# Decoder block: RWKV and attention mixers, 32-expert MoE, gated per-layer input

A Trainium2 kernel in Tile, and a series of changes to it. Each change is traced through the code, then its result is given.

The first part runs as small units in the sequence given by `ORDER`: projections, the RWKV scan, attention, gates and `w_out`, with fp32 weights split into a high and a low F32R part. `pump()` loads weight parts in the order of `keys` whenever `slots["st"]` holds a free slot, and `used`, `low` and `wout` give slots back. The second part loops over 32 experts: one-hot matmuls gather up to 64 tokens, `m1`, `swiglu` and `m2` compute the expert, and a scatter adds the result to `acc`. The tail finishes expert `Z`, applies the gated per-layer input and the final norm, and stores by DMA. Tile orders the engines through the tiles they share, and a new tile of a tag waits until the slot's earlier tile is released.

## The inputs

The reference program's inputs, by name, type and shape:

~~~text
x: float32 [1, 256, 1024]
p: float32 [1, 1, 256, 256]
mix_norm_g: float32 [1, 1024]
w_in: float32 [1, 1024, 5376]
rwkv_mu: float32 [1, 1792]
rwkv_w0: float32 [1, 512]
rwkv_w_up: float32 [1, 64, 512]
rwkv_a0: float32 [1, 512]
rwkv_a_up: float32 [1, 64, 512]
rwkv_g_up: float32 [1, 128, 512]
rwkv_k_k: float32 [1, 512]
rwkv_k_a: float32 [1, 512]
rwkv_r_k: float32 [1, 8, 64]
rwkv_lnx_w: float32 [1, 512]
rwkv_lnx_b: float32 [1, 512]
w_out_a: float32 [1, 512, 1024]
w_out_b: float32 [1, 512, 1024]
w_out: float32 [1, 1024, 1024]
ffn_norm_g: float32 [1, 1024]
router_w: float32 [1, 1024, 32]
router_b: float32 [1, 32]
exp_w1: float32 [1, 32, 1024, 2048]
exp_b1: float32 [1, 32, 2048]
exp_w2: float32 [1, 32, 1024, 1024]
exp_b2: float32 [1, 32, 1024]
ple_norm_g: float32 [1, 1024]
ple_gate_w: float32 [1, 1024, 1024]
ple_proj_w: float32 [1, 256, 1024]
final_norm_g: float32 [1024]
~~~

## The kernel

This version passes the check below. Parts that the changes do not touch are left out, as marked.

~~~python
import math
from contextlib import ExitStack
import concourse.bass as bass
import concourse.tile as tile
from concourse import mybir
from concourse.bass import ds
from concourse._compat import with_exitstack
F32 = mybir.dt.float32
F32R = mybir.dt.float32r
I32 = mybir.dt.int32
U32 = mybir.dt.uint32
AF = mybir.ActivationFunctionType
OP = mybir.AluOpType
AX = mybir.AxisListType
PSUM = bass.MemoryType.PSUM
P = 128
D = 1024
KT = 8
S = 256
TB = 2
NE = 32
TOPK = 4
CAP = 64
SBW = 512
GN_EPS = 64e-5
RMS_EPS = 1e-5
CDEC = math.exp(-0.5)
NREF = 1
NX = NE
WARM = (4, 1, 1)
OVF_AT = 3
B2_AT = 9
PLE_AT = 27
ENG = {'Bb0': 'G', 'T500': 'A', 'TT100': 'V', 'Kt0': 'G', 'E5': 'V', 'T511': 'V', 'Bb1': 'G', 'TT510': 'V', 'km1': 'G', 'km0': 'G', 'vt': 'A', 'E0': 'A', 'T301': 'V', 'TT110': 'V', 'T611': 'V', 'E4': 'V', 'TT401': 'V', 'TT311': 'A', 'Ba1': 'V', 'TT201': 'A', 'E1': 'A', 'T311': 'V', 'T310': 'V', 'T211': 'V', 'T501': 'A', 'T400': 'V', 'T200': 'V', 'Ba0': 'G', 'Kt1': 'G', 'T610': 'A', 'T100': 'V', 'T201': 'A', 'TT310': 'V', 'TT500': 'A', 'TT601': 'A', 'T601': 'V', 'TT411': 'A', 'T210': 'A', 'T101': 'A', 'ARb1': 'G', 'T410': 'V', 'T110': 'A', 'TT610': 'A', 'TT611': 'A', 'TT211': 'V', 'T510': 'V', 'TT501': 'A', 'TT200': 'A', 'TT111': 'A', 'bk': 'A', 'TT410': 'A', 'TT600': 'A', 'T600': 'V', 'TT400': 'A', 'TT301': 'V', 'E2': 'V', 'E3': 'A', 'TT101': 'A', 'TT511': 'A', 'TT300': 'V', 'T300': 'A', 'TT210': 'V', 'T111': 'V', 'T401': 'V', 'T411': 'A', 'Dm200': 'V', 'Dpg00': 'G', 'Dp200': 'V', 'Dm111': 'V', 'Dp211': 'V', 'Dpg10': 'V', 'Dm121': 'V', 'Dm210': 'V', 'Dpg11': 'G', 'Dm110': 'G', 'Dm131': 'V', 'Dpg01': 'G', 'Dp201': 'G', 'Dm130': 'V', 'Xm00': 'V', 'Xm11': 'G', 'al20': 'V', 'al01': 'V', 'al30': 'G', 'al21': 'V', 'al11': 'V', 'al00': 'G', 'al31': 'G', 'al10': 'V', 'TT000': 'A', 'Xm10': 'G', 'TT011': 'V', 'TT010': 'V', 'Xm01': 'G', 'T010': 'V', 'T001': 'V', 'T000': 'V', 'ARb0': 'G', 'Bcu7': 'G'}
ORDER = """
S12 D12 M12.0 M12.1 M12.2 M12.3 pc S8 S9 C0 M8.0 M8.1 C1 D8
M8.2 M8.3 L12.0 D9 L12.1 L8.1 W0 M9.0 M9.1 S6 L8.0 M9.2 D6 W1
W1e M9.3 L9.0 M6.0 L9.1 M6.1 W0e M6.2 S7 D7 A1 M6.3 sc1 A0
sc0 A1e L6.0 kn A0e S10 kp0 G0 kne G1 kp1 sc2 G0e D10
L6.1 M7.0 M7.1 kT M7.2 kb1 sc3 M7.3 S11 Lm1 Lm0 M10.0 M10.1 D11
G1e M10.2 km1 L7.1 Dk1 Di1 svx kb0 M10.3 kkn0 Dp0 Ba0 km0 Di0
L7.0 ARa0 sv kkn1 Bb0 Ba1 M11.0 M11.1 M11.2 Dk0 S13 L10.0 C2 Kt0
# ... lines 43 to 53 left out
M1.1 M1.2 E4 lt510 sp0 sp1 M1.3 E1 S5 lx611 ch0 lt601 D5 M3.0
R0 M3.1 M5.0 M5.1 M5.2 M5.3 D3 U0 cu0 M3.2 M3.3 ch1 ce0 S17
E3 cu1 ce1 lx610 F0 lt610 av0 ae0 av1 ae1 V0 S18 qk2 qk3
E5 lt611 Z1 M17.0 qe2 qe3 sp2 sp3 Y0 ch2 M17.1 cu2 ch3 Gp0
R1 cu3 D17 U1 M17.2 ce2 ce3 M17.3 F1 av2 ae2 av3 ae3 S19
V1 Gp1 qk5 qk4 Gp2 qe4 qe5 sp4 sp5 Y1 E17 M18.0 gn1 D19
M19.0 gn0 D18 ch4 M19.1 M19.2 M19.3 cu4 ch5 M18.1 M18.2 S20 GAR cu5
ce4 ce5 M18.3 E18 gv av4 ae4 av5 ae5 qk6 qk7 M20.0 qe6 sp6
ch6 cu6 qe7 D20 M20.1 M20.2 sp7 gT Sa1 M20.3 Gp3 ch7 gw Sa0
Da1 ce6 cu7 ce7 E19 gb1 Da0 av6 ae6 av7 ae7 go1 E20 oa0
gb0 oae0 oa1 go0 Sb0 oa3 oae1 oa2 oae3 Db0 Sb1 X Q0 ob1
me1 oae2 mh1 Db1 ob0 me0 Q1 q0 ob3 me3 mh0 mh3 ml0 ob2
me2 mh2 ml1 ml2 ml3 w00 Q2 q1 w01 we0 q2 Q3 rw w10
w11 we1 q3 C8 b1T wt0 b1e w20 wu0 wx0 w21 we2 w30 w31
we3 wx1 wt1 wx2 wt2 wt3 ws0 ws1 ws2 wu2 wu1 lg0 lg1 lg2
wu3 lg3 ws3 wx3
"""
@with_exitstack
def tile_decoder_block(
    ctx: ExitStack,
    tc: tile.TileContext,
    x, p, mix_norm_g, w_in, rwkv_mu, rwkv_w0, rwkv_w_up, rwkv_a0, rwkv_a_up,
    rwkv_g_up, rwkv_k_k, rwkv_k_a, rwkv_r_k, rwkv_lnx_w, rwkv_lnx_b,
    w_out_a, w_out_b, w_out, ffn_norm_g, router_w, router_b,
    exp_w1, exp_b1, exp_w2, exp_b2, ple_norm_g, ple_gate_w, ple_proj_w,
    final_norm_g, out,
):
    nc = tc.nc
    V, A, G, PE = nc.vector, nc.scalar, nc.gpsimd, nc.tensor
# ... lines 83 to 86 left out
    cst = ctx.enter_context(tc.tile_pool(name="cst", bufs=1))
    stream = ctx.enter_context(tc.tile_pool(name="stream", bufs=2))
    small = ctx.enter_context(tc.tile_pool(name="small", bufs=2))
# ... lines 90 to 92 left out
    def act(dst, src, fn, **kw):
        if fn in (AF.Exp, AF.Ln):
            if tables[0] != "ln exp":
                A.preload_act_table_set("natural_log_exp_and_others")
            tables[0] = "ln exp"
        elif fn in (AF.Sigmoid, AF.Tanh):
            tables[0] = None
        A.activation(dst, src, fn, **kw)
    def mm(o, l, r, start, stop):
        PE.matmul(o, l, r, start=start, stop=stop)
    pro = ExitStack()
    gpool = pro.enter_context(tc.tile_pool(name="gpool", bufs=1, side="right"))
    apB_cm = ExitStack()
    apB = apB_cm.enter_context(tc.tile_pool(name="apB", bufs=1, side="right"))
    slot_p = ctx.enter_context(tc.tile_pool(name="slot_p", bufs=1))
    apool_cm = ExitStack()
    ap_ = apool_cm.enter_context(tc.tile_pool(name="apool", bufs=1))
    tiles, holder, banks, slabs = {}, {}, {}, {}
    SLAB = {"e1": "p0", "e3": "p0", "e9": "p1", "e14": "p1", "e13": "p2", "e10": "p2", "e2": "p3", "e5": "p3"}
    def slab_half(tag, shape, dtype):
        sl, need = SLAB[tag], (F32R if dtype == F32R else F32)
        if sl not in slabs or slabs[sl].dtype != need:
            slabs[sl] = slot_p.tile([P, 2048], need, tag=sl, name="slab" + sl)
# ... lines 116 to 123 left out
    def new(name, tag, shape, dtype=F32, pool=None, bufs=1):
        if tag in SLAB:
            t = slab_half(tag, shape, dtype)
        else:
            t = (pool or ap_).tile(shape, dtype, tag=tag, name=name.replace(".", "_"), bufs=bufs)
# ... lines 129 to 132 left out
    def T(name):
        t, h, bufs = tiles[name]
        assert name in h[-bufs:], "stale " + name
        return t
# ... lines 137 to 142 left out
    d0 = ap_.tile([P, P], F32, tag="az0", name="d0")
    G.iota(d0, pattern=[[1, P]], base=0, channel_multiplier=-1,
           allow_small_or_imprecise_dtypes=True)
    ident = cst.tile([P, P], F32, name="ident")
    V.tensor_scalar(ident, d0, 0.0, None, op0=OP.is_equal)
    nhalf = cst.tile([P, 16], F32, name="nhalf")
    V.memset(nhalf, -0.5)
# ... lines 150 to 161 left out
    for e in range(NX):
        w1p = [("w1", e, 0, k) for k in range(KT)]
        w2p = [("w2", e - 1, 0, kk) for kk in range(4)] if e else []
        if e == PLE_AT:
# ... lines 166 to 171 left out
    def source(k):
# ... lines 173 to 187 left out
        return gwv[:, 2 * hh:2 * hh + 2, :]
    slots = {"st": [], "wh": [], "wl": []}
    parts, nload = {}, [0]
    def add_slots(kind, pool, *names):
        slots[kind] += [(pool, n) for n in names]
    def slot_tile(kind, dtype):
        sl = slots[kind].pop(0)
        return sl[0].tile([P, 2048], dtype, tag=sl[1], name=sl[1], bufs=1), sl
    def pump():
        while slots["st"] and nload[0] < len(keys):
            k = keys[nload[0]]
            nload[0] += 1
            st, sl = slot_tile("st", F32)
            if k[0] == "po":
                parts[k] = {"st": (st, sl)}
                continue
            src = source(k)
            if len(src.shape) == 4:
                dst = st.rearrange("q (h i c) -> q h i c", h=2, i=2)
                for h in range(2):
                    nc.sync.dma_start(dst[:, h], src[:, h])
            else:
                nc.sync.dma_start(st.rearrange("q (a b) -> q a b", b=src.shape[2]), src)
            parts[k] = {"st": (st, sl), "b": src.shape[2]}
    def high(k):
        assert slots["wh"], "no wh"
        d = parts[k]
        d["wh"] = slot_tile("wh", F32R)
        act(d["wh"][0], d["st"][0], AF.Copy)
    def low(k, eng=None):
        assert slots["wl"], "no wl"
        d = parts[k]
        d["wl"] = slot_tile("wl", F32R)
        (eng or V).tensor_tensor(d["wl"][0], d["st"][0], d["wh"][0].bitcast(F32), op=OP.subtract)
        slots["st"].append(d["st"][1])
        pump()
    def w_part(k, i):
        d = parts[k]
        return d[("wh", "wl")[i]][0].rearrange("q (a b) -> q a b", b=d["b"])
    def w_of(k):
        return w_part(k, 0), w_part(k, 1)
    def used(k):
        d = parts.pop(k)
        if "wh" not in d:
            slots["st"].append(d["st"][1])
            pump()
            return
        slots["wh"].append(d["wh"][1])
        slots["wl"].append(d["wl"][1])
    def spare(shape, dtype):
        assert nload[0] == len(keys)
        pool, tag = slots["st"].pop(0)
        return pool.tile(shape, dtype, tag=tag, name="sp_" + tag, bufs=1)
    pps_cm = ExitStack()
    pps = pps_cm.enter_context(tc.tile_pool(name="pps", bufs=2, space=PSUM))
    def bank(tag, bufs):
        return pps.tile([P, 512], F32, tag=tag, name=tag, bufs=bufs)
    def rstd_of(ss, n, scale, eps, tag):
        ms = small.tile([P, n], F32, tag=tag + "m", name=tag + "m")
        V.tensor_scalar(ms, ss, scale, eps, op0=OP.mult, op1=OP.add)
        r = small.tile([P, n], F32, tag=tag + "r", name=tag + "r")
        G.tensor_tensor(r, ms, nhalf[:, 0:n], op=OP.pow)
        return r
    def col(key, i=0, n=1):
        return pc[:, COL[key] + i:COL[key] + i + n]
    def z_T(k, ps):
        for part in range(4):
            w = w_part(k, part // 2)
            for i in range(2) if k == keys[0] and part < 2 else (part % 2,):
                o = ps[:, i * 256:(i + 1) * 256]
                for kt in range(KT):
                    wt = w[:, kt, i * P:(i + 1) * P]
                    if part > 1:
                        mm(o, wt, hTH[:, kt, :], False, part == 3 and kt == KT - 1)
                    elif k == keys[0]:
                        mm(o, wt, (hTH, hTL)[part][:, kt, :], part + kt + i == 0, False)
# ... lines 264 to 267 left out
    def z_tok(k, ps):
        for part in range(4):
# ... lines 270 to 272 left out
            ts_ = slice(tb * P, (tb + 1) * P)
            for kt in range(KT):
                if part > 1:
                    mm(o, hTH[:, kt, ts_], w[:, kt, :], False, part == 3 and kt == KT - 1)
# ... lines 277 to 279 left out
            yield
    def flat(t):
        return t.rearrange("q a b -> q (a b)")
    def newb(name, tag):
        return new(name, tag, [P, 512], pool=pps, bufs={"z": 2, "r": 2, "t": 4}[tag])
    def copy(key, dst, src):
        if ENG.get(key, "A") == "A":
            act(dst, src, AF.Copy)
        else:
            V.tensor_copy(dst, src)
    def q3(ps):
        return ps.rearrange("q (a b) -> q a b", b=P)
    units, done = {}, set()
    def unit(name, needs=""):
        def reg(fn):
            units[name] = (fn, needs.split())
            return fn
        return reg
# ... lines 298 to 307 left out
    COL = {}
    def put_rows(key, ap, n):
        COL[key] = row[0]
        nc.sync.dma_start(prow[row[0]:row[0] + n, :], ap.rearrange("(n q) -> n q", q=P))
        row[0] += n
# ... lines 313 to 322 left out
    NROW = row[0]
    assert NROW == 58
    pc0 = cst.tile([P, 8], F32, name="pc0")
    pc = cst.tile([P, NROW], F32, name="pc")
# ... lines 327 to 329 left out
    hTH = ap_.tile([P, KT, S], F32R, tag="hTH", name="hTH")
    hTL = ap_.tile([P, KT, S], F32R, tag="hTL", name="hTL")
    junk = [new(f"junk{tb}", f"e{tb + 1}", [P, D]) for tb in range(TB)]
    ps_n = [newb(f"psn{i}", "t") for i in range(4)]
    def rows_T(tb):
        V.tensor_scalar(junk[tb], x_sb[:, tb, :], rs0[tb], None, op0=OP.mult)
        for kt in range(KT):
            PE.transpose(ps_n[kt // 2][:, (kt % 2) * 256 + tb * P:(kt % 2) * 256 + (tb + 1) * P],
                         junk[tb][:, kt * P:(kt + 1) * P], ident)
    rs0 = []
    for tb in range(TB):
        ss = small.tile([P, 1], F32, tag="nss", name="nss")
# ... lines 342 to 354 left out
    omu = ap_.tile([P, 14], F32, tag="omu", name="omu")
    oka = ap_.tile([P, 4], F32, tag="oka", name="oka")
# ... lines 357 to 368 left out
    def e4(name, tag):
        return new(name, tag, [P, 4, S])
    def half(t, c):
        return t[:, 2 * c:2 * c + 2, :]
    def col_slice(h):
        return slice(h * 64, (h + 1) * 64)
# ... lines 375 to 387 left out
    def lerp(z, dst, m, i):
        pv = T(z)[:, i * 256:(i + 1) * 256]
        act(dst, pv, AF.Copy, scale=omu[:, m + i:m + i + 1])
        V.scalar_tensor_tensor(dst[:, 1:S], pv[:, 0:S - 1], col("mu", m + i), dst[:, 1:S],
                               op0=OP.mult, op1=OP.add)
    onesr = cst.tile([P, P], F32R, name="onesr")
    tri_ge = ap_.tile([P, P], F32R, tag="tri_ge", name="tri_ge")
    mask2 = new("mask2", "mask2", [P, 2, P])
    blk = ap_.tile([P, P], F32, tag="blk", name="blk")
    lvl = new("lvl", "lvl", [P, 7, P])
    hsel = ap_.tile([64, 512], F32R, tag="hsel", name="hsel")
# ... lines 399 to 417 left out
    def _():
        for i in range(2):
            V.tensor_scalar(mask2[:, i, :], d0, 0.0, None, op0=(OP.is_gt if i == 0 else OP.is_ge))
# ... lines 421 to 427 left out
    def _():
        for l in range(1, 7):
            V.tensor_scalar(lvl[:, l, :], T("xg"), float(2 ** l), None, op0=OP.is_ge)
    @unit("C5", "C4")
    def _():
        V.tensor_tensor(lvl[:, 1:6, :], lvl[:, 1:6, :], lvl[:, 2:7, :], op=OP.subtract)
    @unit("C6", "C5")
    def _():
        V.tensor_tensor(lvl[:, 1:7, :], lvl[:, 1:7, :], ident.unsqueeze(1).to_broadcast([P, 6, P]), op=OP.add)
    @unit("C7")
    def _():
        V.tensor_scalar(tri_ge, d0, 0.0, None, op0=OP.is_le)
    lo = new("lo", "e8", [P, 2, S])
    @unit("L12.0", "M12.3 pc")
    def _():
        lerp("z12", lo[:, 0, :], 12, 0)
        act(lo[0:64, 0, :], lo[0:64, 0, :], AF.Tanh)
    @unit("L12.1", "M12.3 pc")
    def _():
        lerp("z12", lo[:, 1, :], 12, 1)
        act(lo[:, 1, :], lo[:, 1, :], AF.Sigmoid)
# ... lines 449 to 495 left out
    def blocks(t):
        return t.rearrange("q j (b t) -> q (j b) t", t=P)
# ... lines 498 to 512 left out
    svx = small.tile([P, 4], F32, tag="svx", name="svx", bufs=1)
    sv = small.tile([P, 4], F32, tag="sv", name="sv", bufs=1)
    @unit("svx", "Lm0 Lm1")
    def _():
        V.tensor_tensor(svx, T("Lm")[:, :, P - 1], T("Ls")[:, :, P + 63], op=OP.add)
    def expo(name, tag, src, scale, c):
        if name not in tiles:
            e4(name, tag)
        act(half(T(name), c), half(T(src), c), AF.Exp, scale=scale)
# ... lines 522 to 526 left out
    def _():
        act(sv, svx, AF.Exp, scale=-CDEC)
# ... lines 529 to 536 left out
    def _():
        ssk = new("ssk", "hs", [P, 16], pool=small)
        V.tensor_scalar(ssk, T("kn")[:, 0:16], 1e-24, None, op0=OP.max)
        G.tensor_tensor(ssk, ssk, nhalf, op=OP.pow)
    def heads_T(src, name, tag):
# ... lines 542 to 547 left out
        sT = small.tile([64, S], F32R, tag="sT", name="sT", bufs=1)
# ... lines 549 to 551 left out
    def heads_bcast(sT, ps, c):
        for i in range(2):
            j = 2 * c + i
            mm(ps[:, i * 256:(i + 1) * 256], hsel[:, j * P:(j + 1) * P], sT, True, True)
    @unit("kT", "kne C1")
    def _():
        tiles["kT"] = heads_T(T("ssk"), "kTp", "tH")
    def kb(c):
        heads_bcast(tiles["kT"], newb(f"kb{c}", "r"), c)
# ... lines 561 to 572 left out
    def tt(eng, o, a, b):
        (G if ENG.get(eng, "V") == "G" else V).tensor_tensor(o, a, b, op=OP.mult)
    def ar():
        if "AR" not in tiles:
            new("AR", "AR", [P, 4, 2, S], pool=slot_p)
        return T("AR")
    def ar0(c):
        V.scalar_tensor_tensor(half(ar(), c)[:, :, 0, :], half(T("kkn"), c), -1.0, half(T("Dp"), c),
                               op0=OP.mult, op1=OP.mult)
# ... lines 582 to 593 left out
    yaH = apB.tile([P, 4, S], F32R, tag="yaH", name="yaH")
    yaL = apB.tile([P, 4, S], F32R, tag="yaL", name="yaL")
# ... lines 596 to 626 left out
    V_ALL = ["L10.0", "L10.1", "L11.0", "L11.1"]
# ... lines 628 to 632 left out
    def rk_(c):
        for j in (2 * c, 2 * c + 1):
            V.scalar_tensor_tensor(T("r")[:, j, :], T("r")[:, j, :], col("rk", j), T("kp")[:, j, :],
                                   op0=OP.mult, op1=OP.mult)
    def bonus(c):
        ps = newb(f"bo{c}", "t")
        for i in range(2):
            mm(ps[:, i * 256:(i + 1) * 256], blk, T("r")[:, 2 * c + i, :], True, True)
    def bonus_out(c):
        bv = T("bv") if "bv" in tiles else e4("bv", "e12")
        V.tensor_tensor(flat(half(bv, c)), T(f"bo{c}"), flat(half(T("v"), c)), op=OP.mult)
    def bonus_lb(c):
        for j in (2 * c, 2 * c + 1):
            V.scalar_tensor_tensor(T("bv")[:, j, :], T("bv")[:, j, :], col("lb", j), T("g")[:, j, :],
                                   op0=OP.add, op1=OP.mult)
    def g_lw(c):
        for j in (2 * c, 2 * c + 1):
            act(T("g")[:, j, :], T("g")[:, j, :], AF.Copy, scale=col("lw", j))
# ... lines 651 to 656 left out
    def tname(tb, h):
        return T(f"T{tb}")[:, h, :]
# ... lines 659 to 674 left out
    def lev_t(l, tb, hf):
# ... lines 676 to 682 left out
        X = T(f"X{tb}")[:, hs, :]
# ... lines 684 to 788 left out
    def _():
        V.tensor_tensor(T("yc"), T("yc"), T("g"), op=OP.mult)
    @unit("gT", "gv kT")
    def _():
        tiles["gT"] = heads_T(T("vv"), "gTp", "mask2")
    def gb(c):
        heads_bcast(tiles["gT"], newb(f"gb{c}", "t"), c)
# ... lines 796 to 809 left out
    def gate_out(k):
        i = len(gates)
        gt = new(f"gate{i}", f"gate{i}" if i < 4 else f"gm0_{i - 4}", [P, 2, S], pool=gpool)
        gates[("a", k - 13) if k < 17 else ("b", k - 17)] = gt
        act(flat(gt), T(f"z{k}"), AF.Sigmoid)
    for k in range(13, 21):
        units[f"E{k}"] = ((lambda k=k: gate_out(k)), [f"M{k}.3"])
    def qkv_out(k):
        t = new(f"q{k}", f"qkv{k // 2}", [P, 2, S], bufs=2)
        copy(f"E{k}", flat(t), T(f"z{k}"))
    for k in range(6):
        units[f"E{k}"] = ((lambda k=k: qkv_out(k)), [f"M{k}.3"])
    def diag(t):
        return t.rearrange("q a (c b) -> q a c b", b=P)[:, :, 0:3:2, :]
    def strictly_causal(t):
        d = t.rearrange("q (c b) -> q c b", b=P)[:, 0:3:2, :]
        G.affine_select(d, d, pattern=[[0, 2], [1, P]], compare_op=OP.is_gt, fill=0.0, base=0, channel_multiplier=-1)
    def att_bank(name, tag):
        return newb(name, {"r": "t", "t": "r"}[tag] if ENG.get("B" + name) == "G" else tag)
# ... lines 829 to 838 left out
    def att_qk_out(h):
        ps = T(f"qk{h}")
        act(T(f"at{h}"), ps[:, 0:384], AF.Abs, scale=0.125)
        V.tensor_scalar(T(f"az{h}"), ps[:, 0:384], 0.125, None, op0=OP.mult)
# ... lines 843 to 888 left out
    def out_mm(w, c2, ps, yH, yL):
        wh, wl = w
        for i in range(2):
            o = ps[:, i * 256:(i + 1) * 256]
            cs = slice((2 * c2 + i) * P, (2 * c2 + i + 1) * P)
            for j in range(4):
                mm(o, wh[:, j, cs], yH(j), j == 0, False)
                mm(o, wh[:, j, cs], yL(j), False, False)
                mm(o, wl[:, j, cs], yH(j), False, j == 3)
        return ps
    halves = set()
    def out_done(k):
        if k in halves:
            used(k)
        halves.add(k)
    def out_a(c):
        out_mm(w_of(f"a{c // 2}"), c % 2, newb(f"oa{c}", "z"), lambda j: yaH[:, j, :], lambda j: yaL[:, j, :])
        out_done(f"a{c // 2}")
    def out_a_e(c):
        gt = gates["a", c]
        V.tensor_tensor(flat(gt), flat(gt), T(f"oa{c}"), op=OP.mult)
    for c in range(4):
        units[f"oa{c}"] = ((lambda c=c: out_a(c)), [f"Da{c // 2}"] + [f"ae{j}" for j in range(8)])
        units[f"oae{c}"] = ((lambda c=c: out_a_e(c)), [f"oa{c}", f"E{13 + c}"])
    mH, mL = {}, {}
    def out_b(c):
        out_mm(w_of(f"b{c // 2}"), c % 2, newb(f"ob{c}", "z"),
               lambda j: yb[j // 2][:, j % 2, :], lambda j: yb[2 + j // 2][:, j % 2, :])
        out_done(f"b{c // 2}")
    def merge(c):
        ga, gb = gates["a", c], gates["b", c]
        V.tensor_tensor(flat(gb), flat(gb), T(f"ob{c}"), op=OP.mult)
        (G if ENG.get(f"me{c}", "G") == "G" else V).tensor_tensor(ga, ga, gb, op=OP.add)
    def merge_h(c):
        mH[c] = new(f"mH{c}", f"gm1_{2 * c}", [P, 2, S], F32R, pool=gpool)
        act(mH[c], gates["a", c], AF.Copy)
    def merge_l(c):
        mL[c] = new(f"mL{c}", f"gm1_{2 * c + 1}", [P, 2, S], F32R, pool=gpool)
        V.tensor_tensor(mL[c], gates["a", c], mH[c].bitcast(F32), op=OP.subtract)
# ... lines 928 to 933 left out
    def more_slots(tag):
        add_slots("st", slot_p, tag)
        pump()
        for t, o in SLAB.items():
            if o == tag:
# ... lines 939 to 943 left out
    def _():
        apool_cm.close()
        apB_cm.close()
        ex = sec["ex"] = ctx.enter_context(tc.tile_pool(name="ex", bufs=1, reuse_waits="tile"))
        st2 = ctx.enter_context(tc.tile_pool(name="st2", bufs=1, reuse_waits="tile"))
        add_slots("wh", st2, "wh2")
        acc = sec["acc"] = ex.tile([P, TB, D], F32, name="acc")
        for tb in range(TB):
            nc.sync.dma_start(acc[:, tb, :], xv[:, tb, :])
        y0, y1 = (ex.tile([P, 2, D], F32, tag=f"y{i}", name="xy") for i in range(2))
        gB = sec["gB"] = y0[:, 1, :]
        nc.sync.dma_start(gB, ffn_norm_g[0:1, :].partition_broadcast(P))
        rb = sec["rb"] = ex.tile([P, NE], F32, name="rb")
        nc.sync.dma_start(rb, router_b[0:1, :].partition_broadcast(P))
        rw = sec["rw"] = ex.tile([P, KT, NE], F32, tag="rw", name="rw")
        nc.sync.dma_start(rw, router_w[0].rearrange("(kt q) e -> q kt e", q=P))
        sec["b1f"] = y1[:, 1, :]
        for i in range(2):
            nc.sync.dma_start(sec["b1f"][64 * i:64 * i + 32, :], exp_b1[0][:, i * D:(i + 1) * D])
        sec["b1c"] = ex.tile([P, 2, 8, NE], F32, name="b1c")
        add_slots("st", st2, "st2", "st3", "st4")
        pump()
        sec["xT"] = ex.tile([P, KT, S], F32, tag="xT", name="xT")
        sec["xg"] = [y0[:, 0, :], y1[:, 0, :]]
        sec["ss4"] = small.tile([P, TB, 4], F32, tag="ss4", name="ss4", bufs=1)
    @unit("C8", "X")
    def _():
        iota64, iota32 = (sec["ex"].tile(sh, F32, name=n) for n, sh in
                          (("iota64", [P, 2, CAP]), ("iota32", [P, NE])))
        sec.update(iota64=iota64, iota32=iota32)
        G.iota(iota64, pattern=[[0, 2], [1, CAP]], base=1, channel_multiplier=0,
               allow_small_or_imprecise_dtypes=True)
        G.iota(iota32, pattern=[[1, NE]], base=0, channel_multiplier=0,
               allow_small_or_imprecise_dtypes=True)
        d1 = sec["ex"].tile([P, P], F32, tag="oh", name="d1")
        G.iota(d1, pattern=[[1, P]], base=0, channel_multiplier=-1, allow_small_or_imprecise_dtypes=True)
        sec["triur"] = sec["ex"].tile([P, P], F32R, tag="triur", name="triur")
        V.tensor_scalar(sec["triur"], d1, 0.0, None, op0=OP.is_gt)
    @unit("rw", "X")
    def _():
        rw = sec["rw"]
        V.tensor_tensor(rw, rw, col("ffn", 0, 8).unsqueeze(2).to_broadcast([P, KT, NE]), op=OP.mult)
    @unit("b1T", "X")
    def _():
        for h in range(2):
            ps, r = newb(f"b1p{h}", "t"), slice(64 * h, 64 * h + NE)
            for g in range(2):
                for u in range(4):
                    c, o = 512 * (u // 2) + 2 * (u % 2) + g, (g * 4 + u) * NE
                    PE.transpose(ps[:, o:o + NE], sec["b1f"][r, c:c + 509:4], ident[r, r])
    @unit("b1e", "b1T")
    def _():
        for h in range(2):
            act(sec["b1c"].rearrange("q g (u h) e -> q h (g u) e", h=2)[:, h],
                T(f"b1p{h}")[:, 0:8 * NE].rearrange("q (u e) -> q u e", e=NE), AF.Copy)
    def wout(c, part):
# ... lines 1000 to 1003 left out
        for tb in range(TB):
            o = ps[:, tb * 256:(tb + 1) * 256]
            ts_ = slice(tb * P, (tb + 1) * P)
            for kt in range(KT):
                lH, lL = mH[kt // 2][:, kt % 2, ts_], mL[kt // 2][:, kt % 2, ts_]
                if part == 0:
                    mm(o, lH, w[:, kt, :], tb + kt == 0, False)
                    mm(o, lL, w[:, kt, :], False, False)
                else:
                    mm(o, lH, w[:, kt, :], False, tb == 1 and kt == KT - 1)
        if part == 1:
            used(seq[c])
            for kind in ("wh", "wl")[:c]:
                slots["st"] += slots[kind]
                slots[kind] = []
            pump()
    def wout_add(c):
        cs = slice(c * 256, (c + 1) * 256)
        V.tensor_tensor(sec["acc"][:, :, cs], sec["acc"][:, :, cs], T(f"zw{c}").rearrange("q (a b) -> q a b", b=256),
                        op=OP.add)
    def wout_sq(c):
        cs = slice(c * 256, (c + 1) * 256)
        for tb in range(TB):
            sqj = sec["ex"].tile([P, 256], F32, tag="oh", name="sqj")
            act(sqj, sec["acc"][:, tb, cs], AF.Square, accum_out=sec["ss4"][:, tb, c:c + 1])
    def wout_xg(c):
        cs = slice(c * 256, (c + 1) * 256)
        for tb in range(TB):
            G.tensor_tensor(sec["xg"][tb][:, cs], sec["acc"][:, tb, cs], sec["gB"][:, cs], op=OP.mult)
    def wout_T(c):
        ps = newb(f"xT{c}", "t")
        for i in range(2):
            for tb in range(TB):
                PE.transpose(ps[:, i * 256 + tb * P:i * 256 + (tb + 1) * P],
                             sec["acc"][:, tb, (2 * c + i) * P:(2 * c + i + 1) * P], ident)
    def logits(c):
        if c == 0:
            for tb in range(TB):
                newb(f"lg{tb}", "r")
        for kt in (2 * c, 2 * c + 1):
            for tb in range(TB):
                mm(T(f"lg{tb}")[:, 0:NE], sec["xT"][:, kt, tb * P:(tb + 1) * P], sec["rw"][:, kt, :], kt == 0, kt == KT - 1)
    for c in range(4):
        for tb in range(TB):
# ... lines 1048 to 1051 left out
        units[f"wt{c}"] = ((lambda c=c: wout_T(c)), [f"we{c}"])
        units[f"wu{c}"] = ((lambda c=c: copy(f"wu{c}", flat(sec["xT"][:, 2 * c:2 * c + 2, :]), T(f"xT{c}"))), [f"wt{c}"])
        units[f"lg{c}"] = ((lambda c=c: logits(c)), [f"wu{c}", f"lg{c - 1}" if c else "rw"])
    for n in range(4):
        units[f"Q{n}"] = ((lambda n=n: high(seq[n])), [f"Q{n - 1}" if n else "X"])
# ... lines 1057 to 1071 left out
    def warm(ps, n):
        for _ in range(n):
            mm(ps, ident, acc[:, 0, 0:512], True, True)
    ss = small.tile([P, TB], F32, tag="nss", name="ss2")
    V.tensor_reduce(ss, ss4, axis=AX.X, op=OP.add)
    rs = rstd_of(ss, TB, 1.0 / D, RMS_EPS, "n")
    pro.close()
    eb = ctx.enter_context(tc.tile_pool(name="eb", bufs=1, side="right", reuse_waits="tile"))
    add_slots("st", eb, "st10")
    pump()
    hf = eb.tile([P, TB, D], F32, tag="hf", name="hf")
    rt = ex.tile([P, 4, TB, NE], F32, tag="rw", name="rt")
    lg, slot, Wg, wov_g = (rt[:, i] for i in range(4))
    mx = ex.tile([P, TB, 8], F32, name="mx")
    ix = ex.tile([P, TB, 8], U32, name="ix")
# ... lines 1087 to 1092 left out
    for tag in ("y0", "y1", "xT"):
        add_slots("st", ex, tag)
    pump()
    for tb in range(TB):
        V.max_index(ix[:, tb, :], mx[:, tb, :], lg[:, tb, :])
    gt = ex.tile([P, TB, TOPK], F32, name="gt")
    V.tensor_tensor(gt, mx[:, :, 0:TOPK], mx[:, :, 0:1].to_broadcast([P, TB, TOPK]), op=OP.subtract)
    act(gt, gt, AF.Exp)
    ixf = ex.tile([P, TB, TOPK], F32, name="ixf")
    V.tensor_copy(ixf, ix[:, :, 0:TOPK])
    oh = ex.tile([P, TB * TOPK, NE], F32, tag="oh", name="oh")
# ... lines 1104 to 1106 left out
    mask = ex.tile([P, TB, NE], F32R, name="mask")
    V.tensor_reduce(mask, oh.rearrange("q (b k) e -> q b e k", k=TOPK), axis=AX.X, op=OP.max)
    warm(bank("z", 2), WARM[0])
    rkp = bank("t", 4)
    mm(rkp[:, 0:NE], sec["triur"], mask[:, 0, :], True, True)
# ... lines 1112 to 1118 left out
    cnt = small.tile([P, 1], F32, tag="cnt", name="cnt")
    V.tensor_reduce(cnt, rkc[:, 0:NE], axis=AX.X, op=OP.max)
    warm(bank("z", 2), WARM[1])
    pps_cm.close()
    xps = ctx.enter_context(tc.tile_pool(name="xps", bufs=1, space=PSUM, reuse_waits="tile"))
    def xbank(tag, bufs=1):
        return xps.tile([P, 512], F32, tag=tag, name=tag, bufs=bufs)
    xp_t, xs_t, pp_t, pt_t, gu_t, gt_t, hp_t, y_t, ps_t, p_t, gte_t, pw_t = ({} for _ in range(12))
    i64 = iota64.rearrange("q a b -> q (a b)")
    def onehots(e):
        p_t[e] = eb.tile([P, TB, P], F32, tag="p2", name="p2", bufs=2)
        for tb in range(TB):
            (G if e > 1 else V).tensor_scalar(p_t[e][:, tb, :], i64, slot[:, tb, e:e + 1], None, op0=OP.is_equal)
    def weigh(e):
        pw_t[e] = eb.tile([P, TB, P], F32, tag="pw", name="pw")
# ... lines 1134 to 1136 left out
    def halves_of(ps):
        return ps[0:64, :], ps[64:128, :]
    def gather(e):
        ps = xs_t[e] = xbank("m")
        for tb in range(TB):
            for n, o in enumerate(halves_of(ps)):
                mm(o, p_t[e][:, tb, 0:CAP], hf[:, tb, n * 512:(n + 1) * 512], tb == 0, tb == 1)
    def gather_mid(e):
        xs_t[e, "s"] = eb.tile([P, 512], F32, tag="sg", name="xs")
        act(xs_t[e, "s"], xs_t.pop(e), AF.Copy)
    def gather_T(e):
        ps = xs_t[e] = xbank("m")
        for c in range(4):
            PE.transpose(ps[:, c * P:(c + 1) * P], xs_t[e, "s"][:, c * P:(c + 1) * P], ident)
    def gather_out(e):
        xp_t[e] = eb.tile([P, KT, CAP], F32, tag="xp", name="xp", bufs=2)
        act(xp_t[e].rearrange("q (n c) s -> q n c s", n=2), xs_t.pop(e).rearrange("q (c n s) -> q n c s", c=4, n=2),
            AF.Copy)
    def scat_T(e):
        ps = pp_t[e] = xbank("m")
        for tb in range(TB):
            PE.transpose(ps[:, tb * P:(tb + 1) * P], pw_t[e][:, tb, :], ident)
    def scat_out(e):
        ps = pp_t.pop(e)[:, 0:S]
        pt_t[e] = eb.tile([P, S], F32R, tag="pt", name="pt", bufs=2)
        V.tensor_scalar(pt_t[e], ps, 0.0, None, op0=OP.is_gt)
        gte_t[e] = small.tile([P, 1], F32, tag="gte", name="gte", bufs=4)
        V.tensor_reduce(gte_t[e], ps, axis=AX.X, op=OP.add)
    def m1(e, k):
        w = parts["w1", e, 0, k]["st"][0]
        for c in range(2):
            if k == 0:
                ps_t["gu", e, c] = xbank(f"gu{c}")
            for h, o in enumerate(halves_of(ps_t["gu", e, c])):
                n = 2 * h + c
                mm(o, xp_t[e][:, k, :], w[:, n * 512:(n + 1) * 512], k == 0, k == KT - 1)
        used(("w1", e, 0, k))
    def m1_out(e):
        gu_t[e] = eb.tile([P, 2, 512], F32, tag="gu", name="gu")
        for c in range(2):
            ps = ps_t.pop(("gu", e, c)).rearrange("q (f two) -> q two f", two=2)
            o = gu_t[e][:, :, c * 256:(c + 1) * 256]
            if c == 0:
                act(o, ps, AF.Copy)
            else:
                V.tensor_copy(o, ps)
    def tr(e):
        gt_t[e] = (xbank("gT"), xbank("uT"))
        for g in range(2):
            for a in range(2):
                for i in range(2):
                    u = 2 * a + i
                    PE.transpose(gt_t[e][g][:, u * P:(u + 1) * P], gu_t[e][:, g, 256 * a + i:256 * a + 256:2], ident)
    def swiglu(e):
        gp, up = gt_t.pop(e)
        gs, sg = (eb.tile([P, 512], F32, tag=n, name=n) for n in ("gs", "sg"))
        if e < Z:
            us = eb.tile([P, 512], F32, tag="us", name="us")
        else:
            us = flat(eb.tile([P, KT, CAP], F32, tag="xp", name="usz", bufs=2))
        for g, (o, ps) in enumerate(((gs, gp), (us, up))):
            V.tensor_tensor(o.rearrange("q (u s) -> q u s", s=CAP), ps.rearrange("q (u s) -> q u s", s=CAP),
                            b1c[:, g, :, e:e + 1].to_broadcast([P, 8, CAP]), op=OP.add)
            if g == 0:
                V.tensor_scalar(gs, gs, 7.0, None, op0=OP.min)
                act(sg, gs, AF.Sigmoid, scale=1.702)
            else:
                V.tensor_scalar(us, us, 7.0, -7.0, op0=OP.min, op1=OP.max)
        V.tensor_tensor(gs, gs, sg, op=OP.mult)
        V.scalar_tensor_tensor(us, us, 1.0, gs, op0=OP.add, op1=OP.mult)
        hp_t[e] = us.rearrange("q (u h s) -> q u h s", u=4, h=2)
    def m2(e, kk):
        if kk == 0:
# ... lines 1210 to 1217 left out
    def m2_out(e, n=None):
        yH, yL = (eb.tile([P, 512], F32R, tag=f"y{t}", name="y" + t) for t in "HL")
        y_t[e, n] = yH, yL
        ps = ps_t.pop(("y", e, n) if n is not None else ("y", e))
        act(yH, ps, AF.Copy, scale=gte_t[e])
        V.scalar_tensor_tensor(yL, ps, gte_t[e], yH.bitcast(F32), op0=OP.mult, op1=OP.subtract)
    def add_to(tb, n, ps):
        cs = slice(n * 512, (n + 1) * 512)
        V.tensor_tensor(acc[:, tb, cs], acc[:, tb, cs], ps, op=OP.add)
# ... lines 1227 to 1240 left out
    gsum = small.tile([P, TB], F32, tag="gsum", name="gsum")
    cnti = small.tile([P, 1], I32, tag="cnti", name="cnti")
    def slot_gates():
# ... lines 1244 to 1249 left out
        V.tensor_copy(cnti, cnt)
        V.scalar_tensor_tensor(wov_g, slot, float(CAP), Wg, op0=OP.is_gt, op1=OP.mult)
    b2_t = {}
    def b2_load():
        b2w = ex.tile([NE, D + S], F32, name="b2s")
# ... lines 1255 to 1257 left out
        for tb in range(TB):
            PE.transpose(ps[0:NE, tb * P:(tb + 1) * P], Wg[:, tb, :], ident)
        b2_t["g"] = b2w[:, D:D + S]
        V.tensor_copy(b2_t["g"], ps[0:NE, 0:S])
# ... lines 1262 to 1266 left out
    def overflow():
        with tc.For_i(0, NE, 1) as ei:
            wcol = small.tile([P, TB], F32, tag="wcol", name="wcol", bufs=1)
            V.tensor_copy(wcol, wov_g[:, :, ds(ei, 1)].rearrange("q b o -> q (b o)"))
            with tc.For_i(0, D, P) as hu:
                gu = eb.tile([P, TB, 256], F32, tag="sg", name="ogu")
                for tb in range(TB):
                    nc.sync.dma_start(gu[:, tb, :], exp_b1[0, ds(ei, 1), ds(hu * 2, 256)].partition_broadcast(P))
                with tc.For_i(0, D, P) as r:
                    st = eb.tile([P, 1, 256], F32, tag="us", name="ow")
                    nc.sync.dma_start(st, exp_w1[0, ds(ei, 1), ds(r, P), ds(hu * 2, 256)].rearrange("o q f -> q o f"))
                    for tb in range(TB):
                        hx = eb.tile([P, P], F32, tag="ox", name="hx")
                        V.tensor_copy(hx, hf[:, tb, ds(r, P)])
                        ps = xbank("m")
                        PE.transpose(ps[:, 0:P], hx, ident)
                        hxT = eb.tile([P, P], F32, tag="ox", name="hxT")
                        V.tensor_copy(hxT, ps[:, 0:P])
                        mm(ps[:, 256:512], hxT, st[:, 0, :], True, True)
                        V.tensor_tensor(gu[:, tb, :], gu[:, tb, :], ps[:, 256:512], op=OP.add)
                hT = eb.tile([P, S], F32, tag="yL", name="hT")
                ps = xbank("m")
                for tb in range(TB):
                    g2 = gu[:, tb, :].rearrange("q (f two) -> q two f", two=2)
                    gs = eb.tile([P, 512], F32, tag="yH", name="ogs")
                    V.tensor_scalar(gs[:, 0:P], g2[:, 0, :], 7.0, None, op0=OP.min)
                    act(gs[:, P:2 * P], gs[:, 0:P], AF.Sigmoid, scale=1.702)
                    V.tensor_tensor(gs[:, 0:P], gs[:, 0:P], gs[:, P:2 * P], op=OP.mult)
                    V.tensor_scalar(gs[:, P:2 * P], g2[:, 1, :], 7.0, -7.0, op0=OP.min, op1=OP.max)
                    V.scalar_tensor_tensor(gs[:, 0:P], gs[:, P:2 * P], 1.0, gs[:, 0:P], op0=OP.add, op1=OP.mult)
                    PE.transpose(ps[:, tb * P:(tb + 1) * P], gs[:, 0:P], ident)
                V.tensor_copy(hT, ps[:, 0:S])
                for m in range(2):
                    cm = slice(m * 512, (m + 1) * 512)
                    st = eb.tile([P, 1, 512], F32, tag="us", name="ow2")
# ... lines 1302 to 1310 left out
    def ple_load():
        ple_t["p"] = eb.tile([P, TB, 256], F32, tag="ple_p", name="ple_p")
        G.dma_start(ple_t["p"], p.rearrange("(tb q) c -> q tb c", q=P))
    def ple_T():
        ps = xbank("m")
        for kt in range(2):
            for tb in range(TB):
                PE.transpose(ps[:, kt * 256 + tb * P:kt * 256 + (tb + 1) * P],
                             ple_t["p"][:, tb, kt * P:(kt + 1) * P], ident)
        ple_t["pT"] = eb.tile([P, 2, S], F32, tag="ple_p", name="pT")
        act(flat(ple_t["pT"]), ps, AF.Copy)
    def ple(u):
        n, tb = divmod(u, 2)
# ... lines 1324 to 1332 left out
    def squares(k, n, tb):
        cs = slice(n * 512, (n + 1) * 512)
        sq = eb.tile([P, 2, 512], F32, tag="gu", name="sq")
        act(sq[:, 0, :], acc[:, tb, cs], AF.Square, accum_out=fin[k][:, tb, n:n + 1])
    def rstd2(k, tb):
        r = fin["r" + k, tb] = small.tile([P, 1], F32, tag="r2" + k, name="r2", bufs=2)
# ... lines 1339 to 1341 left out
    def x2_T(j, tag):
        ps = fin["T", j] = xbank(tag)
        for i in range(2):
            for tb in range(TB):
                kt = 2 * j + i
                PE.transpose(ps[:, i * 256 + tb * P:i * 256 + (tb + 1) * P], acc[:, tb, kt * P:(kt + 1) * P], ident)
    def x2_out(j):
        if j % 2 == 0:
            fin["HL", j // 2] = spare([P, 2, 4, S], F32R)
        H, L = (fin["HL", j // 2][:, i] for i in range(2))
        for i in range(2):
            k = 2 * (j % 2) + i
            pv = fin["T", j][:, i * 256:(i + 1) * 256]
            g = gcols[:, 2 * j + i:2 * j + i + 1]
            act(H[:, k, :], pv, AF.Copy, scale=g)
            V.scalar_tensor_tensor(L[:, k, :], pv, g, H[:, k, :].bitcast(F32), op0=OP.mult, op1=OP.subtract)
    def pg_hi(j):
        wh = fin["w", j, 0] = spare([P, 2, D], F32R)
        act(flat(wh), parts["pg", 0, 0, j]["st"][0], AF.Copy)
    def pg_lo(j):
        wl = fin["w", j, 1] = spare([P, 2, D], F32R)
        d = parts["pg", 0, 0, j]
        V.tensor_tensor(flat(wl), d["st"][0], flat(fin["w", j, 0]).bitcast(F32), op=OP.subtract)
        slots["st"].append(d["st"][1])
    def pg(j, n, tb, which=(0, 1)):
        wh, wl = (fin["w", j, i] if i in which else None for i in range(2))
        if j == 0 and 0 in which:
            fin["pg", n, tb] = xbank((("gu0", "gu1"), ("uT", "y"))[tb][n])
        ps = fin["pg", n, tb]
        H, L = (fin["HL", j // 2][:, i] for i in range(2))
        cs, ts_ = slice(n * 512, (n + 1) * 512), slice(tb * P, (tb + 1) * P)
        for i in range(2):
            k = 2 * (j % 2) + i
            if 0 in which:
                mm(ps, H[:, k, ts_], wh[:, i, cs], j + i == 0, False)
                mm(ps, L[:, k, ts_], wh[:, i, cs], False, False)
            if 1 in which:
                mm(ps, H[:, k, ts_], wl[:, i, cs], False, j == 3 and i == 1)
    def pg_out(n, tb, i):
        cs = slice(n * 512, (n + 1) * 512)
        if i == 0:
            fin["sg", n, tb] = eb.tile([P, 512], F32, tag=("gs", "sg", "yH", "yL")[2 * tb + n], name="psg")
            act(fin["sg", n, tb], fin["pg", n, tb], AF.Sigmoid, scale=fin["rs1", tb])
        else:
            sg_ = fin["sg", n, tb]
            V.tensor_tensor(sg_, sg_, ple_t["out"][:, tb, cs], op=OP.mult)
            V.tensor_tensor(acc[:, tb, cs], acc[:, tb, cs], sg_, op=OP.add)
    def fb_load():
        fin["fB"] = spare([P, D], F32)
        nc.sync.dma_start(fin["fB"], final_norm_g.unsqueeze(0).partition_broadcast(P))
    ov = out.rearrange("(tb q) d -> q tb d", q=P)
    def final(tb, n):
        cs = slice(n * 512, (n + 1) * 512)
        V.scalar_tensor_tensor(acc[:, tb, cs], acc[:, tb, cs], fin["rs2", tb], fin["fB"][:, cs], op0=OP.mult, op1=OP.mult)
        (A if n == 0 else nc.sync).dma_start(ov[:, tb, cs], acc[:, tb, cs])
    Z = NX - 1
    fin["s1"] = small.tile([P, TB, 2], F32, tag="s1", name="s1", bufs=1)
    fin["s2"] = small.tile([P, TB, 2], F32, tag="s2", name="s2", bufs=1)
    b2_at = {B2_AT: b2_load, B2_AT + 1: lambda: b2(0), B2_AT + 2: lambda: b2(1)}
    for e in range(NX):
# ... lines 1402 to 1442 left out
        if e == OVF_AT:
            over = nc.values_load(cnti[0:1, 0:1], min_val=0, max_val=S)
            with tc.If(over > CAP):
                overflow()
        nxt = e + 2 if e else 1
# ... lines 1448 to 1455 left out
        if nxt < NX:
            gather_out(nxt)
    def fill(n, tag="m"):
        ps = xbank(tag)
        for _ in range(n):
            mm(ps, ident, hf[:, 0, 0:512], True, True)
    def last(n):
        ps = ps_t["y", Z, n] = xbank(("y", "m")[n])
        for a in range(2):
            w = parts["w2", Z, n, a]["st"][0].rearrange("q (h i c) -> q h i c", h=2, i=2)
            for i in range(2):
                for h, o in enumerate(halves_of(ps)):
                    mm(o, hp_t[Z][:, 2 * a + i, h, :], w[:, h, i, :], a + i == 0, a + i == 2)
            used(("w2", Z, n, a))
# ... lines 1470 to 1475 left out
    GROUPS = [(n, tb) for tb in range(TB) for n in range(2)]
# ... lines 1477 to 1482 left out
    for tb in range(TB):
        scatter(Z - 1, tb)
    last(0)
    m2_out(Z, 0)
    pg_hi(0)
    fill(WARM[2])
    last_scatter(0)
    for j in range(2):
        x2_T(j, ("gT", "sc0")[j])
    for j in range(2):
        x2_out(j)
    pg_lo(0)
    last(1)
    m2_out(Z, 1)
    for g in GROUPS:
        pg(0, *g, (0,))
    last_scatter(1)
    for g in GROUPS:
        pg(0, *g, (1,))
    for j in (2, 3):
        x2_T(j, ("gT", "m")[j % 2])
    pg_hi(1)
    pg_lo(1)
    for g in GROUPS:
        pg(1, *g)
# ... lines 1508 to 1537 left out
_INS = ["x", "p", "mix_norm_g", "w_in", "rwkv_mu", "rwkv_w0", "rwkv_w_up", "rwkv_a0", "rwkv_a_up",
# ... lines 1539 to 1542 left out
_OUTS = [((1, 256, 1024), "float32")]
def kernel(**inputs):
# ... lines 1545 to 1551 left out
    for name in _INS:
        a = _np.ascontiguousarray(inputs[name])
        arrays[f"in_{name}_dram"] = a
        args.append(nc.dram_tensor(f"in_{name}_dram", a.shape, _mybir.dt.from_np(a.dtype),
                                   kind="ExternalInput").ap())
    for i, (shape, dtype) in enumerate(_OUTS):
        dt = _mybir.dt.from_np(_np.dtype(dtype))
        args.append(nc.dram_tensor(f"out_{i}_dram", shape, dt, kind="ExternalOutput").ap())
# ... lines 1560 to 1564 left out
~~~

## The check

Each version is built for the chip and then run in the instruction-level simulator with its race detector on. The run must end, and the outputs must be finite and agree with the reference within bounds. A version can fail by a data race (a PSUM bank conflict among them), a semaphore race, a deadlock, NaN or inf, wrong values, a read of memory that it has not written, or a refusal by the build. The simulator fills memory that was never written with NaN and refuses most reads of bytes that still belong to an earlier tile. Tile gives a tile its slot at its first write; tiles of one tag take their slots in the order in which the code first writes them, while other ready work may be reordered; a deadlock over slots is found when the kernel is built.

## Change 1, to the kernel above

~~~diff
--- before.py
+++ after.py
@@ -1189,11 +1189,7 @@
                     PE.transpose(gt_t[e][g][:, u * P:(u + 1) * P], gu_t[e][:, g, 256 * a + i:256 * a + 256:2], ident)
     def swiglu(e):
         gp, up = gt_t.pop(e)
-        gs, sg = (eb.tile([P, 512], F32, tag=n, name=n) for n in ("gs", "sg"))
-        if e < Z:
-            us = eb.tile([P, 512], F32, tag="us", name="us")
-        else:
-            us = flat(eb.tile([P, KT, CAP], F32, tag="xp", name="usz", bufs=2))
+        gs, us, sg = (eb.tile([P, 512], F32, tag=n, name=n) for n in ("gs", "us", "sg"))
         for g, (o, ps) in enumerate(((gs, gp), (us, up))):
             V.tensor_tensor(o.rearrange("q (u s) -> q u s", s=CAP), ps.rearrange("q (u s) -> q u s", s=CAP),
                             b1c[:, g, :, e:e + 1].to_broadcast([P, 8, CAP]), op=OP.add)
~~~

The change gives `us` in `swiglu` the tag "us" for every expert, where expert `Z` took a slot of tag "xp" before, and creates it between `gs` and `sg`. Two things are to be checked: whether every read of `hp_t[Z - 1]` by `m2` comes before the first write of expert `Z`'s `us`, and whether `hp_t[Z]` keeps its "us" slot until `last(1)` has read it.

`hp_t[e]` is a view of `us`, tag "us" has one buffer in `eb`, and `m2(e, kk)` is its reader. In the kernel above experts 0 to 30 already share that slot, so in each round from 1 to 30 of `for e in range(NX)` the reads of expert `e - 1` stand before `swiglu(e)` writes. Tile delays expert 31's write of `us` behind the reads of `hp_t[30]`, until that tile is released. Those matmuls need nothing that `swiglu(31)` produces, so the wait ends.

The printed tiles of tag "us" are those of `swiglu` and `overflow`. `overflow()` is called at `e == OVF_AT`, which is 3, and expert 31 is the last to pass `swiglu`. `last(0)` and `last(1)` read `hp_t[Z]` in eight matmuls each and count as its accessors, so the slot stays with `hp_t[Z]` through `last(1)`.

Verdict: it passes the check.

Result: the version passed the check.

## Change 2, on top of change 1

This one passes the check and is taken as given; later changes start from it.

~~~diff
--- before.py
+++ after.py
@@ -27,7 +27,7 @@
 CDEC = math.exp(-0.5)
 NREF = 1
 NX = NE
-WARM = (4, 1, 1)
+WARM = (4, 1, 2, 3)
 OVF_AT = 3
 B2_AT = 9
 PLE_AT = 27
@@ -63,10 +63,10 @@
 Da1 ce6 cu7 ce7 E19 gb1 Da0 av6 ae6 av7 ae7 go1 E20 oa0
 gb0 oae0 oa1 go0 Sb0 oa3 oae1 oa2 oae3 Db0 Sb1 X Q0 ob1
 me1 oae2 mh1 Db1 ob0 me0 Q1 q0 ob3 me3 mh0 mh3 ml0 ob2
-me2 mh2 ml1 ml2 ml3 w00 Q2 q1 w01 we0 q2 Q3 rw w10
-w11 we1 q3 C8 b1T wt0 b1e w20 wu0 wx0 w21 we2 w30 w31
-we3 wx1 wt1 wx2 wt2 wt3 ws0 ws1 ws2 wu2 wu1 lg0 lg1 lg2
-wu3 lg3 ws3 wx3
+me2 mh2 ml1 ml2 ml3 w00 w01 we0 rw q1 w10 w11 C8 b1T
+b1e wt0 Q2 we1 w20 Q3 q2 q3 wu0 wx0 w21 w30 we2
+w31 we3 wx1 wt1 wx2 wt2 wt3 ws0 ws1 ws2 wu2 wu1
+lg0 lg1 lg2 wu3 lg3 ws3 wx3
 """
 @with_exitstack
 def tile_decoder_block(
@@ -1013,10 +1013,9 @@
                     mm(o, lH, w[:, kt, :], False, tb == 1 and kt == KT - 1)
         if part == 1:
             used(seq[c])
-            for kind in ("wh", "wl")[:c]:
-                slots["st"] += slots[kind]
-                slots[kind] = []
-            pump()
+            if c == 3:
+                slots["st"] += slots["wh"] + slots["wl"]
+                pump()
     def wout_add(c):
         cs = slice(c * 256, (c + 1) * 256)
         V.tensor_tensor(sec["acc"][:, :, cs], sec["acc"][:, :, cs], T(f"zw{c}").rearrange("q (a b) -> q a b", b=256),
@@ -1488,6 +1487,7 @@
     for j in range(2):
         x2_out(j)
     pg_lo(0)
+    fill(WARM[3])
     last(1)
     m2_out(Z, 1)
     for g in GROUPS:
~~~

## Change 3, on top of change 2

~~~diff
--- before.py
+++ after.py
@@ -1146,7 +1146,8 @@
     def gather_T(e):
         ps = xs_t[e] = xbank("m")
         for c in range(4):
-            PE.transpose(ps[:, c * P:(c + 1) * P], xs_t[e, "s"][:, c * P:(c + 1) * P], ident)
+            o = 256 * (c // 2) + c % 2
+            PE.transpose(ps[:, c * P:(c + 1) * P], xs_t[e, "s"][:, o:o + 255:2], ident)
     def gather_out(e):
         xp_t[e] = eb.tile([P, KT, CAP], F32, tag="xp", name="xp", bufs=2)
         act(xp_t[e].rearrange("q (n c) s -> q n c s", n=2), xs_t.pop(e).rearrange("q (c n s) -> q n c s", c=4, n=2),
@@ -1182,13 +1183,15 @@
     def tr(e):
         gt_t[e] = (xbank("gT"), xbank("uT"))
         for g in range(2):
-            for a in range(2):
-                for i in range(2):
-                    u = 2 * a + i
-                    PE.transpose(gt_t[e][g][:, u * P:(u + 1) * P], gu_t[e][:, g, 256 * a + i:256 * a + 256:2], ident)
+            for u in range(4):
+                PE.transpose(gt_t[e][g][:, u * P:(u + 1) * P], gu_t[e][:, g, u:u + 509:4], ident)
     def swiglu(e):
         gp, up = gt_t.pop(e)
-        gs, us, sg = (eb.tile([P, 512], F32, tag=n, name=n) for n in ("gs", "us", "sg"))
+        gs, sg = (eb.tile([P, 512], F32, tag=n, name=n) for n in ("gs", "sg"))
+        if e < Z:
+            us = eb.tile([P, 512], F32, tag="us", name="us")
+        else:
+            us = flat(eb.tile([P, KT, CAP], F32, tag="xp", name="usz", bufs=2))
         for g, (o, ps) in enumerate(((gs, gp), (us, up))):
             V.tensor_tensor(o.rearrange("q (u s) -> q u s", s=CAP), ps.rearrange("q (u s) -> q u s", s=CAP),
                             b1c[:, g, :, e:e + 1].to_broadcast([P, 8, CAP]), op=OP.add)
~~~

The change alters the column strides that `gather_T` and `tr` transpose, and puts expert `Z`'s `us` in a slot of tag "xp". Two things are to be checked: whether the `exp_w1` rows loaded for `m1` follow the feature order that `gather_T` now gives `xp_t`, and whether `b1c` and the w2 rows follow the hidden-unit order `u:u + 509:4` of `tr`.

`gather` puts features 0 to 511 in partitions 0 to 63 and features 512 to 1023 in partitions 64 to 127. In the version it starts from, `gather_T` takes columns from `c * P`, so `xp_t[e]` at partition q and k = 4n + c holds feature 128k + q, which `m1` multiplies by row q of w1 part k. Now `o = 256 * (c // 2) + c % 2` with step 2 puts feature 512n + 256(c // 2) + 2q + c % 2 there. At k = 0, q = 1 feature 2 meets weight row 1. The diff leaves `source` alone, so `m1` contracts features with the wrong rows.

`b1T` reads from `512 * (u // 2) + 2 * (u % 2) + g` in steps of 4, so `b1c` holds unit 512h + 256(u // 2) + 2q + u % 2. `tr` now yields unit 512h + 4q + u: at h = 0, u = 0, q = 1 unit 4 gets the bias of unit 2, and the w2 rows keep the old order too. This second fault acts later, on sums that `m1` has already spoiled. The "xp" slot moves no value.

Verdict: it gives wrong values.

Result: the version gave wrong values.

~~~text
output 0 (1, 256, 1024): relative error 4.918e-01 (under 2e-2 is asked for); farthest at (0, 79, 118): -23.699682235717773 for -0.24829453229904175
~~~

## Change 4, on top of change 2

~~~diff
--- before.py
+++ after.py
@@ -1188,7 +1188,11 @@
                     PE.transpose(gt_t[e][g][:, u * P:(u + 1) * P], gu_t[e][:, g, 256 * a + i:256 * a + 256:2], ident)
     def swiglu(e):
         gp, up = gt_t.pop(e)
-        gs, us, sg = (eb.tile([P, 512], F32, tag=n, name=n) for n in ("gs", "us", "sg"))
+        gs, sg = (eb.tile([P, 512], F32, tag=n, name=n) for n in ("gs", "sg"))
+        if e < Z:
+            us = eb.tile([P, 512], F32, tag="us", name="us")
+        else:
+            us = flat(eb.tile([P, KT, CAP], F32, tag="xp", name="usz", bufs=2))
         for g, (o, ps) in enumerate(((gs, gp), (us, up))):
             V.tensor_tensor(o.rearrange("q (u s) -> q u s", s=CAP), ps.rearrange("q (u s) -> q u s", s=CAP),
                             b1c[:, g, :, e:e + 1].to_broadcast([P, 8, CAP]), op=OP.add)
~~~

The change makes `swiglu` take expert `Z`'s `us` from the two slots of tag "xp", while all earlier experts keep tag "us". Two things are to be checked: whether the "xp" tile that `usz` replaces has had its last read by `m1` before `swiglu(Z)` writes, and whether `hp_t[Z]` keeps that slot until `last(1)` has read it.

`gather_out` makes one "xp" tile per expert, so 32 tiles pass through two slots and `usz` is the 33rd. `swiglu(31)` starts from `gt_t[31]`, which `tr` fills from `gu_t[31]`, which `m1_out(31)` copies from the sums of all eight `m1(31, k)` calls. Those sums sit in banks "gu0" and "gu1" with one buffer each, so `m1(31, 0)` could write them only after `m1_out(30)` had read the finished sums of expert 30. The reads of the last two "xp" tiles are thus over before `us` is written, and the slot that `usz` takes is free.

The tile `[P, KT, CAP]` holds 8 x 64 = 512 values per partition, which `flat` turns into the [P, 512] shape of `gs`. `hp_t[Z]` is a view of it. Tag "xp" is created in `gather_out`, whose printed call is guarded by `if nxt < NX`, and in the branch for `e` equal to `Z`, so `usz` is the last of its tag. `last(0)` and `last(1)` read it in eight matmuls each, and its release waits for them all.

Verdict: it passes the check.

Result: the version passed the check.
